# A change to a kernel

A Trainium2 kernel in raw Bass. Each change is traced through the code before it is run; then its result is given, and at the end why.

## The inputs

From the reference program:

~~~python
D_MODEL = 1024
BATCH = 1
SEQ = 256
DEPTH = 2
DEC_BATCH = 1
DEC_SEQ = 512
PAST_LEN = 128
GRID_W = 64
N_MIXERS = 2
EXPAND = 2
BRANCH_WIDTH = EXPAND * D_MODEL
SSD_HEAD_DIM = 64
SSD_HEADS = BRANCH_WIDTH // SSD_HEAD_DIM
SSD_GROUPS = 4
SSD_STATE = 128
SSD_CONV = 5
SSD_CHUNK = 128
SSD_CONV_DIM = BRANCH_WIDTH + 2 * SSD_GROUPS * SSD_STATE
NA_HEAD_DIM = 64
NA_HEADS = BRANCH_WIDTH // NA_HEAD_DIM
NA_KH = 8
NA_KW = 16
MEM_TOKENS = 256
MEM_HEADS = 4
MEM_HEAD_DIM = D_MODEL // MEM_HEADS
MEM_WIDTH = MEM_HEADS * MEM_HEAD_DIM
MIX_WIDTH = BRANCH_WIDTH + MEM_WIDTH
SSD_IN = MIX_WIDTH + SSD_CONV_DIM + 2 * SSD_HEADS + MEM_WIDTH
NA_IN = MIX_WIDTH + 3 * BRANCH_WIDTH + MEM_WIDTH
N_SSD_LAYERS = (DEPTH + 1) // 2
N_NA_LAYERS = DEPTH // 2
EPS = 1e-6
kernel_name = 'hybrid_ssd_natten_memory_encoder'
_drawn_inputs = setup_inputs
def setup_inputs(seed: int = 0) -> dict:
    key = jax.random.key(seed)
    ks = jax.random.split(key, 20)
    f32 = jnp.float32
    def nrm(k, shape, scale):
        return jax.random.normal(k, shape, f32) * scale
    def dt_bias(k):
        dt = jnp.exp(jax.random.uniform(k, (N_SSD_LAYERS, SSD_HEADS), f32,
                                        np.log(1e-3), np.log(1e-1)))
        return dt + jnp.log(-jnp.expm1(-dt))
    def a_log(k):
        return jnp.log(jax.random.uniform(k, (N_SSD_LAYERS, SSD_HEADS), f32, 1.0, 16.0))
    return {
        'x_prompt': nrm(ks[0], (BATCH, SEQ, D_MODEL), 1.0),
        'x_sample': nrm(ks[1], (DEC_BATCH, DEC_SEQ, D_MODEL), 1.0),
        'mem_prompt': nrm(ks[2], (BATCH, MEM_TOKENS, D_MODEL), 1.0),
        'mem_sample': nrm(ks[3], (DEC_BATCH, MEM_TOKENS, D_MODEL), 1.0),
        'pre_g': 1.0 + nrm(ks[4], (DEPTH, D_MODEL), 0.02),
        'post_g': 1.0 + nrm(ks[5], (DEPTH, D_MODEL), 0.02),
        'mem_g': 1.0 + nrm(ks[6], (DEPTH, D_MODEL), 0.02),
        'w_mem_kv': nrm(ks[7], (DEPTH, D_MODEL, 2 * MEM_WIDTH), D_MODEL ** -0.5),
        'w_out': nrm(ks[8], (DEPTH, MIX_WIDTH, D_MODEL), MIX_WIDTH ** -0.5),
        'ssd_w_in': nrm(ks[9], (N_SSD_LAYERS, D_MODEL, SSD_IN), D_MODEL ** -0.5),
        'ssd_conv_w': nrm(ks[10], (N_SSD_LAYERS, SSD_CONV, SSD_CONV_DIM), SSD_CONV ** -0.5),
        'ssd_conv_b': nrm(ks[11], (N_SSD_LAYERS, SSD_CONV_DIM), 0.02),
        'ssd_dt_bias_f': dt_bias(ks[12]),
        'ssd_dt_bias_b': dt_bias(ks[13]),
        'ssd_a_log_f': a_log(ks[14]),
        'ssd_a_log_b': a_log(ks[15]),
        'ssd_d': 1.0 + nrm(ks[16], (N_SSD_LAYERS, SSD_HEADS), 0.02),
        'ssd_norm_g': 1.0 + nrm(ks[17], (N_SSD_LAYERS, BRANCH_WIDTH), 0.02),
        'na_w_in': nrm(ks[18], (N_NA_LAYERS, D_MODEL, NA_IN), D_MODEL ** -0.5),
        'na_rpb': nrm(ks[19], (N_NA_LAYERS, NA_HEADS, 2 * NA_KH - 1, 2 * NA_KW - 1), 0.1),
    }
def setup_inputs(seed=0):
    import zlib
    import numpy as np
    out = dict(_drawn_inputs(seed))
    spreads = {}
    factors = {'mem_g': 8.0, 'ssd_d': 14.027, 'ssd_norm_g': 8.413, 'na_rpb': 22.668}
    for name, (base, spread) in spreads.items():
        noise = np.random.default_rng([zlib.crc32(name.encode()), seed]).standard_normal(out[name].shape)
        drawn = base * np.exp(spread * noise) if base else spread * noise
        out[name] = jnp.asarray(drawn.astype(out[name].dtype))
    for name, factor in factors.items():
        out[name] = (out[name] * factor).astype(out[name].dtype)
    return out
~~~

## The kernel

This version passes the check below. Parts that the changes do not touch are left out, as marked.

~~~python
from contextlib import ExitStack
import concourse.bass as bass
from concourse import mybir
P = 128
D = 1024
KC = D // P
NP_, NS = 256, 512
T = NP_ + NS
NT = T // P
MIX = 3072
INNER = 2048
CONV = 3072
# ... lines 13 to 23 left out
class Count:
    def __init__(self, start=0):
        self.base, self.k, self.start, self.per = 0, start, start, None
    def enter(self, i, per):
        self.at, self.per, self.base = self.k, per, i * per
# ... lines 29 to 36 left out
class Chain:
    def __init__(self, eng, sem, start=0):
        self.eng, self.sem, self.n = eng, sem, Count(start)
    def add(self, ins):
        ins.then_inc(self.sem, 1)
        self.n.next()
        return self.n.value
    def wait(self, value=None):
        self.eng.wait_ge(self.sem, self.n.value if value is None else value)
# ... lines 46 to 48 left out
def encoder_kernel(nc, x_prompt, x_sample, mem_prompt, mem_sample, pre_g, post_g, mem_g, w_mem_kv, w_out,
# ... lines 50 to 52 left out
    with ctx:
        ctx.enter_context(nc.allow_non_contiguous_dma(reason="small constants"))
        def sb(name, shape, dt=F32):
            return ctx.enter_context(nc.sbuf_tensor(name, shape, dt))
        def sem(name):
            return ctx.enter_context(nc.semaphore(name))
# ... lines 59 to 62 left out
        acc = sb("acc", [P, NT, D])
        ident, mask_u, mask_l, ones = (sb(n, [P, P]) for n in ("ident", "mask_u", "mask_l", "ones"))
        eps = sb("eps", [P, 1])
        rssd = sb("rssd", [P, NT])
        NR, TAIL = 25032, 1352
        phases = iter(range(9))
        bank = [ctx.enter_context(nc.psum_tensor(f"bank{i}", [P, 512], F32)) for i in range(8)]
        DB, A = bank[0:2], bank[2:8]
        class Region:
            def __init__(self, phase, size=NR):
                self.at, self.size = 0, size
                self.R = phase.enter_context(nc.sbuf_tensor(f"R{next(phases)}", [P, size], F32))
# ... lines 75 to 94 left out
        raw_landed = [sem("raw_landed0"), sem("raw_landed1")]
        w_ready, unit_done = sem("w_ready"), sem("unit_done")
        half_done, dense_free = sem("half_done"), sem("dense_free")
        out_done, out_added = sem("out_done"), sem("out_added")
        mix_ready = sem("mix_ready")
        passed, constants = sem("passed"), sem("constants")
        dve_c, act_c, pool_c = sem("dve_c"), sem("act_c"), sem("pool_c")
# ... lines 102 to 110 left out
        def load_unit(sp, src, dims):
            s = U["sp"].k % 2
            dst = Wraw[:, s, :].rearrange("p (k c) -> p k c", k=dims)
            sp.wait_ge(w_ready, U["sp"].value + 1)
            settle(sp)
            sp.dma_start(dst, src).then_inc(raw_landed[s], 16)
            U["sp"].next()
        def load_f(sp, w, col):
            load_unit(sp, w.rearrange("(k p) c -> p k c", p=P)[:, :, col], KC)
# ... lines 120 to 123 left out
        def split_unit(pool):
# ... lines 125 to 129 left out
            pool.tensor_scalar(Wh[:, s, :], Wraw[:, s, :], 1.0, 1.0, ALU.mult, ALU.mult).then_inc(pool_c, 1)
# ... lines 131 to 160 left out
        def act_take(act, fns, units=1, between=None):
            u, h, hd = U["act"], HF["act"], HD["act"]
            for n, fn in enumerate(fns):
# ... lines 164 to 172 left out
                fn(DB[h.k % 2]).then_inc(dense_free, 1)
                h.next()
        def take_spans(act, dst, func=ACT.Copy, scale=1.0):
# ... lines 176 to 178 left out
        def pe_out_tiles(pe, tiles, mix=MIXED):
# ... lines 180 to 206 left out
        def dve_out_tiles(dve, half, tiles, then=None, first=False):
            u, o, od = U["dve"], OF["dve"], OD["dve"]
            for i in tiles:
                dst = acc[:, i, half * 512:(half + 1) * 512]
# ... lines 211 to 216 left out
                if first:
                    dve.tensor_copy(dst, A[4 + o.k % 2][:, :]).then_inc(out_added, 1)
                else:
                    dve.tensor_tensor(dst, A[4 + o.k % 2][:, :], dst, ALU.add).then_inc(out_added, 1)
# ... lines 221 to 241 left out
        def setup():
            def sync(sp):
                pass
            def gpsimd(pool):
# ... lines 246 to 250 left out
                c.add(pool.memset(ones[:, :], 1.0))
                c.link(pool.memset(eps[:, :], EPS))
                c.add(pool.affine_select(out=ident[:, :], in_=ident[:, :], compare_op=ALU.not_equal, fill=1.0,
# ... lines 254 to 263 left out
                act.sem_inc(dense_free, 2)
                act.wait_ge(constants, 1)
            def vector(dve):
                dve.sem_inc(out_added, 2)
# ... lines 268 to 275 stand in the diff
                    sem(f"{name}_{x}") for x in ("sums", "roots", "normed", "turned", "hi", "lo"))
            def act_root(self, act, cols):
                act.activation(self.sd[:, cols], self.ss[:, cols], ACT.Sqrt, scale=1.0 / D, bias=eps[:, 0:1])\
                    .then_inc(self.roots, 1)
            def act_sums(self, act, junk, ready=None, then=None, each=False):
                n = len(self.tiles)
                for i, x in enumerate(self.tiles):
                    if ready is not None:
# ... lines 284 to 287 left out
                    if each:
                        act.wait_ge(self.sums, i + 1)
                        self.act_root(act, slice(i, i + 1))
                    if then is not None:
                        then(i)
                if not each:
                    act.wait_ge(self.sums, n)
                    self.act_root(act, slice(0, n))
            def act_turned(self, act, i):
                for half in range(2):
                    act.wait_ge(self.turned, 2 * i + half + 1)
                    k = slice(4 * half, 4 * half + 4)
                    act.activation(self.where(self.H[0], k, i), self.src(i, half), ACT.Copy).then_inc(self.hi, 1)
            def src(self, i, half):
                b = self.banks[(2 * i + half) % len(self.banks)][:, :]
                if self.where.rows is None or self.where.rows(i) is None:
# ... lines 304 to 308 left out
            def dve_roots(self, dve, c):
                n = len(self.tiles)
                dve.wait_ge(self.roots, 1)
                c.link(dve.reciprocal(self.r[:, 0:n], self.sd[:, 0:n]))
# ... lines 313 to 320 stand in the diff
                    dve.wait_ge(self.hi, 2 * i + half + 1)
                    dve.tensor_tensor(self.where(self.H[1], k, i), self.src(i, half),
                                      self.where(self.H[0], k, i).bitcast(F32), ALU.subtract).then_inc(self.lo, 1)
            def pe(self, pe, i):
                pe.wait_ge(self.normed, i + 1)
                n = len(self.banks)
                for half in range(2):
                    if 2 * i + half >= n:
                        pe.wait_ge(self.lo, 2 * i + half - n + 1)
                    for k in range(4):
                        kk = 4 * half + k
                        mm = pe.transpose(self.banks[(2 * i + half) % n][:, k * P:(k + 1) * P],
                                          self.xn[i % 2][:, kk * P:(kk + 1) * P], ident[:, :])
                    mm.then_inc(self.turned, 1)
            def pe_end(self, pe):
                pe.wait_ge(self.lo, 2 * len(self.tiles))
        class Part:
            def __init__(self, sync, gpsimd, scalar, vector, tensor):
                self.sync, self.gpsimd, self.scalar, self.vector, self.tensor = sync, gpsimd, scalar, vector, tensor
        def run_block(*parts):
            with nc.Block() as block:
                @block.sync
                def _(sp):
# ... lines 344 to 346 left out
                def _(pool):
# ... lines 348 to 350 left out
                def _(act):
# ... lines 352 to 354 left out
                def _(dve):
# ... lines 356 to 358 left out
                def _(pe):
# ... lines 360 to 372 left out
        def tensor_at(name, at, shape, dt):
            with ExitStack() as own:
                if at:
                    own.enter_context(nc.sbuf_tensor(name + "_at", [P, at], F32))
                return own.enter_context(nc.sbuf_tensor(name, shape, dt))
        class Next:
            def begins(self, part):
                self.mem_norm, self.load_mem, self.load_mem_gain, self.mem_sums, self.mem_roots = (
                    part.mem_norm, part.load_mem, part.load_mem_gain, part.mem_sums, part.mem_roots)
        class Places:
            def __init__(self, phase):
                self.mix = tensor_at("M_last", 0, [P, 3, T], F32R)
                self.r = Region(phase, NR - 2 * KC * 512)
            def __call__(self, at, *dims):
                self.r.at = at
                return self.r(*dims)
        class ValueBlock:
            def __init__(self, place):
                self.tiles = [place(3840 + 512 * i, 512) for i in range(8)] + [place(9200 + 512 * i, 512) for i in range(2)]
# ... lines 392 to 398 stand in the diff
                              .rearrange("(k p) c -> p k c", p=P), 2)
# ... lines 400 to 406 stand in the diff
                for _ in range(4):
                    U["act"].next()
                for t in range(NT):
                    if t < NT - 1:
# ... lines 411 to 413 left out
                    act.activation(self.tiles[t], self.banks[t][:, :], ACT.Copy).then_inc(self.taken, 1)
# ... lines 415 to 437 left out
        def memory_phase(phase, L, pre=None, place=None, ssd=None):
            w_in = (ssd_w_in if L == 0 else na_w_in)[0]
            q_col, z_col = (S_Q if L == 0 else N_QM), INNER
            wkv = w_mem_kv[L]
            if L == 0:
# ... lines 443 to 445 left out
                small = [r(10) for _ in range(3)]
                nmax, psum_, pinv = r(NT), r(NT), r(NT)
                pre.window(r)
                xn = xx = [r(D), r(D)]
                gain = r(D)
                mem_all = r(4, D)
                mem = [mem_all[:, i, :] for i in range(4)]
            else:
# ... lines 454 to 456 left out
                small = [place(8192 + 10 * i, 10) for i in range(3)]
                nmax, psum_, pinv = (place(8222 + NT * i, NT) for i in range(3))
                mem = [place(o, D) for o in (8240, 9264, 10288, 12864)]
                gain, post_gain = place(2048, D), place(0, D)
                xn, xx = [place(15488, D), place(3072, D)], [place(15488, D), place(11328, D)]
                macc, res = mem[0:2], mem[2:4]
                post = [place(15424 + NT * i, NT) for i in range(3)]
            with ExitStack() as kv_only:
                Mem_h, Mem_l = (kv_only.enter_context(nc.sbuf_tensor(f"Mem_{x}{L}", [P, KC, 512], F32R)) for x in "hl")
            with ExitStack() as heads:
                qm, zm, pT, gated = (heads.enter_context(nc.sbuf_tensor(f"{x}{L}", [P, 2, T], F32))[:, :, :]
                                     for x in ("qm", "zm", "pT", "gated"))
                prob = heads.enter_context(nc.sbuf_tensor(f"prob{L}", [P, NT, 256], F32))
            if L:
                with ExitStack() as after:
                    place.heads = Region(after, 2 * KC * 512 - T)
# ... lines 473 to 479 stand in the diff
                sem(n + x) for x in ("v_done", "v_taken", "scored", "max_ready", "prob_ready", "prob_normed"))
            p_turned, pT_ready, mixed, gate_ready, hi_ready = (
                sem(n + x) for x in ("p_turned", "pT_ready", "mixed", "gate_ready", "hi_ready"))
            stored = sem(n + "stored")
            post_gain_landed, summed, added, post_sums, post_root, post_scaled, x1_stored = (
                sem(n + x) if L else None for x in ("post_gain_landed", "summed", "added", "post_sums", "post_root",
                                                    "post_scaled", "x1_stored"))
            macc_landed, res_landed = ([sem(f"{n}{x}{i}") for i in range(2)] if L else None
                                       for x in ("macc_landed", "res_landed"))
            where = InOrder() if L == 0 else ByColumn()
            def timed(x, q, out):
                if L == 0:
                    return x
                pat = "(r c) -> {} c r" if out else "(c r) -> {} c r"
# ... lines 494 to 502 stand in the diff
            if L == 0:
                order[0:2] = ["k_by_group"] * 2
            for h in range(4):
                order += [f"z{h}"] * 2
                if h < 3:
                    order += ([] if pre is None else [f"pre{h}"]) + [f"q{h + 1}"]
# ... lines 509 to 512 left out
            order += (["v_block"] * 4 if pre is None else ["pre3"]) + ["out3"] * 2
# ... lines 514 to 516 left out
            V_BANK = [A[4], A[5], DB[k_halves % 2], DB[(k_halves + 1) % 2]]
# ... lines 518 to 521 left out
                return unit0 + order.index(f"out{h}")
            def out_unit(h):
                return out_at(h) + 2 + 2
            if pre is not None:
                pre.scheduled(unit0 + len(order), half0 + halves(order), evicted, scored, mixed, stored)
# ... lines 527 to 534 stand in the diff
                    sp.dma_start(macc[i % 2], macc_dram[i * P:(i + 1) * P, :]).then_inc(macc_landed[i % 2], 16)
                def load_res(i):
                    if i >= 2:
# ... lines 538 to 558 stand in the diff
                        sp.dma_start(post_gain, post_g[0:1, :].broadcast_to([P, D])).then_inc(post_gain_landed, 16)
                    if L == 1 and 3 <= u <= 4:
                        load_macc(2 * u - 4)
                        load_macc(2 * u - 3)
                    if L == 1 and 7 <= u <= 10:
# ... lines 564 to 572 stand in the diff
                                  .rearrange("(k p) c -> p k c", p=P), 2)
                if L == 1:
                    for i in range(NT):
                        sp.wait_ge(added, i + 1)
                    sp.dma_start(x1_dram.rearrange("(i p) c -> p i c", p=P), acc[:, :, :]).then_inc(x1_stored, 16)
                def load_head(h, base):
                    for s in range(2):
                        load_f(sp, w_in, slice(base + h * 256 + s * P, base + h * 256 + (s + 1) * P))
                load_head(0, q_col)
                for h in range(4):
                    load_head(h, z_col)
                    if pre is not None and h == 0:
                        sp.wait_ge(x_norm.turned, 2 * NT)
                        pre.sync(sp, None)
                    if pre is not None and h < 3:
# ... lines 588 to 600 left out
                if L == 0:
# ... lines 602 to 604 left out
                    sp.dma_start(macc_dram.rearrange("(i p) c -> p i c", p=P), acc[:, :, :])\
                        .then_inc(stored, 16)
# ... lines 607 to 610 left out
            def scalar(act):
                if L == 0:
                    act.activation(pinv[:, 0:1], eps[:, 0:1], ACT.Sqrt)
                    def landed(i):
                        if i < 3:
                            act.wait_ge((mem_landed[0], second_landed, mem_landed[1])[i], 16)
# ... lines 617 to 623 left out
                def take_group(u, g):
# ... lines 625 to 631 left out
                    act.activation(kT[:, u, 256 * g:256 * g + 256], DB[h.k % 2][:, 0:256], ACT.Copy)\
                        .then_inc(dense_free, 1)
                    h.next()
                def take_v(half):
                    for _ in range(4):
                        U["act"].next()
                    for i, t in enumerate(V_ORDER[half]):
                        if i < 3:
                            act.wait_ge(v_done, 3 * half + i + 1)
                        else:
                            act.wait_ge(unit_done, U["act"].value + 2)
                        act.activation(v_at[t][half], V_BANK[t][:, :], ACT.Copy)\
                            .then_inc(v_taken, 1)
# ... lines 645 to 652 stand in the diff
                        take_k(u)
                        x_norm.act_turned(act, u - 2)
                    for half in range(2):
                        take_v(half)
                else:
                    ss, sd, _ = post
                    for i in range(NT):
# ... lines 660 to 662 left out
                        act.activation(xx[1], acc[:, i, :], ACT.Square, accum_out=ss[:, i:i + 1]).then_inc(post_sums, 1)
# ... lines 664 to 666 left out
                    act.activation(sd, ss, ACT.Sqrt, scale=1.0 / D, bias=eps[:, 0:1]).then_inc(post_root, 1)
# ... lines 668 to 681 left out
                for h in range(4):
                    if h:
# ... lines 684 to 686 left out
                        act.activation(Mh[:, :, :], gated, ACT.Copy).then_inc(hi_ready, 1)
# ... lines 688 to 709 left out
                    act.activation(pT[:, :, 0:NP_], A[3][:, :].rearrange("p (m t) -> p m t", m=2), ACT.Copy)\
                        .then_inc(pT_ready, 1)
                    for m in range(2):
                        act.wait_ge(p_turned, h * 3 + 2 + m)
                        act.activation(pT[:, m, NP_:T], A[4 + m][:, :], ACT.Copy).then_inc(pT_ready, 1)
                    if h < 3:
                        take_q(h + 1, 1)
                def last_high():
                    act.wait_ge(gate_ready, 12)
                    act.wait_ge(unit_done, out_unit(2))
                    act.activation(Mh[:, :, :], gated, ACT.Copy).then_inc(hi_ready, 1)
                if pre is not None:
# ... lines 722 to 725 left out
                    place.v.scalar(act, 0)
                for _ in range(2):
                    U["act"].next()
            def vector(dve):
                c = chain(dve, "dve")
# ... lines 731 to 737 stand in the diff
                        if i % 2:
# ... lines 739 to 745 stand in the diff
                        if i:
                            x_norm.dve_low(dve, i - 1)
                    x_norm.dve_low(dve, NT - 1)
                else:
                    for i in range(NT):
                        dve.wait_ge(macc_landed[i % 2], 16 * (i // 2 + 1))
                        dve.scalar_tensor_tensor(acc[:, i, :], acc[:, i, :], rssd[:, i:i + 1], macc[i % 2],
                                                 ALU.mult, ALU.add).then_inc(summed, 1)
# ... lines 754 to 756 left out
                    for i in range(NT):
                        dve.scalar_tensor_tensor(acc[:, i, :], acc[:, i, :], post[2][:, i:i + 1], post_gain,
                                                 ALU.mult, ALU.mult).then_inc(post_scaled, 1)
                        dve.wait_ge(res_landed[i % 2], 16 * (i // 2 + 1))
                        dve.wait_ge(post_scaled, i + 1)
                        dve.tensor_tensor(acc[:, i, :], acc[:, i, :], res[i % 2], ALU.add).then_inc(added, 1)
                    x_norm.dve_roots(dve, c)
                    dve.wait_ge(gain_landed, 32)
# ... lines 765 to 769 left out
                dve.wait_ge(x_norm.normed, NT)
                if L == 1:
                    dve.wait_ge(x1_stored, 16)
                for h in range(4):
# ... lines 774 to 794 left out
                    dve.tensor_tensor(timed(gated[:, :, 0:NP_], 0, True),
                                      timed(A[0][:, :].rearrange("p (f t) -> p f t", f=2), 0, False),
                                      timed(zm[:, :, 0:NP_], 0, False), ALU.mult).then_inc(gate_ready, 1)
                    for f in range(2):
                        dve.wait_ge(mixed, h * 3 + 2 + f)
                        dve.tensor_tensor(timed(gated[:, f, NP_:T], 1, True), timed(A[1 + f][:, :], 1, False),
                                          timed(zm[:, f, NP_:T], 1, False), ALU.mult).then_inc(gate_ready, 1)
# ... lines 802 to 804 left out
                    if pre is not None:
                        pre.vector(dve, h, "low")
                U["dve"].k = out_at(3)
                for half in range(2):
# ... lines 809 to 815 stand in the diff
                else:
                    mem_norm.pe_end(pe)
                def keys_by_group():
                    w, h = U["pe"], HF["pe"]
                    for g in range(2):
                        if g:
                            mem_norm.pe_end(pe)
                        for u in range(2):
# ... lines 824 to 828 left out
                            for k in range(KC):
                                for i, (y, x) in enumerate(((wh, Mem_h), (wh, Mem_l), (wl, Mem_h))):
                                    mm = pe.matmul(DB[h.k % 2][:, 0:256], y[:, k, :], x[:, k, 256 * g:256 * g + 256],
                                                   start=(k == 0 and i == 0), stop=(k == KC - 1 and i == 2))
                            h.next()
                            if g:
                                mm.then_inc(unit_done, 1)
# ... lines 836 to 842 stand in the diff
                    if order[u] == "k":
                        pe_dense(pe, [(0, 512)], H=(Mem_h, Mem_l))
                    elif u == 0:
                        keys_by_group()
                    if L == 0 and 1 <= u <= NT:
                        x_norm.pe(pe, u - 1)
                pe.wait_ge(out_added, OF["pe"].value + 2)
                for u in range(8):
# ... lines 851 to 855 left out
                    for i, t in enumerate(V_ORDER[half]):
                        tok = slice(t * P, (t + 1) * P)
# ... lines 858 to 876 left out
                for h in range(4):
# ... lines 878 to 912 left out
                    pe.wait_ge(pT_ready, h * 3 + 3)
# ... lines 914 to 935 left out
            def load_mem(sp, i):
                src = (mem_prompt if i < 2 else mem_sample)[0, i % 2 * P:(i % 2 + 1) * P, :]
                sp.dma_start(mem[i], src).then_inc(mem_landed[i // 2], 16)
            def load_mem_gain(sp):
                sp.dma_start(gain, mem_g[1:2, :].broadcast_to([P, D])).then_inc(gain_landed, 16)
            def mem_sums(act):
                mem_norm.act_sums(act, place(0, D), lambda i: act.wait_ge(mem_landed[i // 2], 32) if i % 2 == 0 else None)
            def mem_roots(dve, c):
                dve.wait_ge(gain_landed, 16)
# ... lines 945 to 948 left out
        class Prelude:
            def __init__(self):
                self.cst = [sem(f"g_const{i}") for i in range(3)]
                (self.cw_turned, self.dt_steps, self.dt_dve, self.dt_pe, self.acs_stored, self.ab_landed,
                 self.conv_done, self.silu_done, self.zeroed, self.pads_set, self.padded) = (
                    sem("g_" + x) for x in ("cw_turned", "dt_steps", "dt_dve", "dt_pe", "acs_stored", "ab_landed",
                                            "conv_done", "silu_done", "zeroed", "pads_set", "padded"))
            def window(self, r):
# ... lines 957 to 972 left out
                with ExitStack() as tail:
                    tail.enter_context(nc.sbuf_tensor("heads_room", [P, 2 * KC * 512], F32))
# ... lines 975 to 989 left out
            def load_ab(self, sp, n):
                sp.dma_start(self.ab.rearrange("p d h t -> p d (h t)"),
                             acs_dram.rearrange("(d h) t -> d (h t)", d=2)[:, n * 2 * T:(n + 1) * 2 * T]
                             .unsqueeze(0).broadcast_to([P, 2, 2 * T])).then_inc(self.ab_landed, 16)
            def sync(self, sp, h):
                load_x, load_b, load_c = self.loads(sp)
                if h is None:
# ... lines 997 to 1005 left out
                    for h in range(2):
                        sp.dma_start(self.dcol[64 * h:64 * h + 64, :], ssd_d[0].rearrange("(n h) -> h n", h=2)[h:h + 1, :]
                                     .broadcast_to([64, PAIRS])).then_inc(cst[2], 16)
# ... lines 1009 to 1049 left out
            def scalar(self, act, h, at):
# ... lines 1051 to 1053 left out
                if (h, at) == (0, "z"):
                    act.wait_ge(self.cw_turned, 1)
                    act.activation(self.cw, A[0][:, 0:160], ACT.Copy).then_inc(dt_steps, 1)
# ... lines 1057 to 1075 left out
                elif (h, at) == (2, "z"):
# ... lines 1077 to 1079 left out
                    act.activation(self.acsf[x64, 0:512], A[4][x64, :], ACT.Copy).then_inc(dt_steps, 1)
                    act.activation(self.acsf[x64, 512:T], A[5][x64, 0:256], ACT.Copy).then_inc(dt_steps, 1)
# ... lines 1082 to 1168 left out
            def tensor(self, pe, h):
                stage, a_tok = self.stage, self.a_tok
                if h == 0:
                    pe.wait_ge(self.cst[0], 48)
                    pe.transpose(A[0][:, 0:120], stage[0:120, 0, :], ident[0:120, 0:120])
                    pe.transpose(A[0][:, 120:160], stage[0:40, 1, :], ident[0:40, 0:40]).then_inc(self.cw_turned, 1)
# ... lines 1175 to 1203 left out
        def ssd_phase(phase, pre, nxt, mixes):
# ... lines 1205 to 1218 left out
            ab_landed, conv_done, silu_done, padded, stored = (
                pre.ab_landed, pre.conv_done, pre.silu_done, pre.padded, pre.stored)
            (bt_turned, bc_done, cb_taken, bt_taken, x_turned, x_scaled, states_done, prev_set, carried, seg_ready, seg_exp,
             ab_exp, dec_ready, cs_ready, y_done, gated, hi_ready, sq_done, sq_summed, summed, reduced, rooted,
             expanded) = (
                sem("g_" + x) for x in (
# ... lines 1225 to 1304 left out
            def scalar(act):
# ... lines 1306 to 1315 left out
                for n in range(PAIRS):
# ... lines 1317 to 1347 left out
                    act.activation(prev[:, 1, 3, :], A[3][:, 3 * P:4 * P], ACT.Copy).then_inc(prev_set, 1)
# ... lines 1349 to 1377 left out
                    act.activation(mix(n)[0], y, ACT.Copy, scale=cw[:, n + 144:n + 145]).then_inc(hi_ready, 1)
# ... lines 1379 to 1388 left out
            def vector(dve):
# ... lines 1390 to 1408 left out
                for n in range(PAIRS):
# ... lines 1410 to 1463 left out
                    dve.tensor_tensor(seg, seg, both_heads(cb_l), ALU.mult).then_inc(dec_ready, 1)
# ... lines 1465 to 1490 left out
                    elif out_in(n):
                        U["dve"].k = out_unit(n)
                        dve.wait_ge(dense_free, evicted(dense))
                        if n == 2:
                            dve.wait_ge(stored, 16)
# ... lines 1496 to 1510 left out
                    dve.tensor_tensor(y, y, z, ALU.mult).then_inc(gated, 1)
# ... lines 1512 to 1537 left out
            def tensor(pe):
# ... lines 1539 to 1621 left out
                for half in range(2):
                    for k in range(2):
# ... lines 1624 to 1626 left out
                        nxt.mem_norm.pe(pe, 2 * half + k)
                    pe_out_tiles(pe, (4, 5), last_mix)
            nxt.counts = unit0 + unit_index(PAIRS) + 2, half0 + 2 * dense_index(PAIRS), mix0 + 8
            nxt.stored, nxt.expanded = stored, expanded
            return Part(sync, gpsimd, scalar, vector, tensor)
        def attention_phase(phase, place, begun):
# ... lines 1633 to 1637 left out
            B = [(0, 0, 256, NP_ + 128, NP_ + 64, 0, 3), (0, 256, 256, NP_ + 256, NP_ + 192, 0, 4),
                 (1, 0, 192, NP_, NP_, 256, 2), (1, 192, 192, NP_ + 384, NP_ + 320, 448, 5),
                 (2, 0, 160, 0, 0, 640, 0), (2, 160, 160, 128, 96, 800, 1)]
            S_AT = [0, 256, 512, 704, 896, 1056]
            IN_ORDER = (4, 5, 2, 3, 0, 1)
# ... lines 1643 to 1649 stand in the diff
            ss, sd, rr = (place(8112 + NT * i, NT) for i in range(3))
            PT, Sb, Bm = heads(2, 12, P), heads(2, NSC), heads(2, NM)
            res_a, res_b, res_c = place(4992, 3, D), place(9200, 2, D), place(12096, 1, D)
            res = [res_a[:, i, :] for i in range(3)] + [res_b[:, i, :] for i in range(2)] + [res_c[:, 0, :]]
            gain, junk = place(13120, D), place(14144, D)
            (bm_ready, scored, max_ready, prob_ready, prob_normed, p_turned, pT_ready, pv_done, gated, hi_ready) = (
                sem("n_" + x) for x in (
                    "bm_ready", "scored", "max_ready", "prob_ready", "prob_normed", "p_turned", "pT_ready",
                    "pv_done", "gated", "hi_ready"))
            gain_landed, prompt_gated = sem("n_gain_landed"), sem("n_prompt_gated")
            bias_landed = [sem("n_bias_landed0"), sem("n_bias_landed1")]
            res_landed, squared, rooted, inverted, normed, done, stored, gain_up, done_last = (
                sem("n_" + x) for x in ("res_landed", "squared", "rooted", "inverted", "normed", "done", "stored",
                                        "gain_up", "done_last"))
            GAIN = A[2:4]
            def p_banks(n, h):
                return [A[3], DB[0], DB[1]] if n == LAST and h else A[3 * h:3 * h + 3]
# ... lines 1667 to 1678 left out
            def load_res(sp, part):
                r, i, n = ((res_a, 0, 3), (res_b, 3, 2), (res_c, 5, 1))[part]
                sp.dma_start(r, x1_dram[i * P:(i + n) * P, :].rearrange("(i p) c -> p i c", p=P)).then_inc(res_landed, 16)
            def sync(sp):
                def step(n, a, prev):
# ... lines 1684 to 1707 left out
                    if n == 1:
                        sp.wait_ge(begun.mixed, 12)
                        sp.wait_ge(begun.x1_stored, 16)
                        sp.dma_start(gain, post_g[1:2, :].broadcast_to([P, D])).then_inc(gain_landed, 16)
# ... lines 1712 to 1714 left out
                def end():
# ... lines 1716 to 1719 left out
                    for i in range(NT):
# ... lines 1721 to 1724 left out
                        dst = y_prompt[0, i * P:(i + 1) * P, :] if i < 2 else y_sample[0, (i - 2) * P:(i - 1) * P, :]
                        sp.dma_start(dst, acc[:, i, :]).then_inc(stored, 16)
                    sp.wait_ge(stored, 16 * NT)
                steps(step, end)
            def gpsimd(pool):
# ... lines 1730 to 1768 left out
                def end():
# ... lines 1770 to 1772 left out
                    for i in range(NT - 1):
                        pool.wait_ge(normed, i + 1)
                        pool.tensor_tensor(acc[:, i, :], acc[:, i, :], res[i], ALU.add).then_inc(done, 1)
                steps(step, end)
            def scalar(act):
                def probs(n, h):
                    act.wait_ge(max_ready, n * 2 + (h + 1))
                    for b, (_, _, w, _, _, _, o) in enumerate(B):
                        s = Sb[:, h, S_AT[b]:S_AT[b] + w]
                        i = act.activation(s, s, ACT.Exp, bias=nmax[:, o, h:h + 1],
                                           accum_out=sums[:, o, h:h + 1])
                    i.then_inc(prob_ready, 1)
                def take_pt(n):
                    for h in range(2):
                        act.wait_ge(p_turned, n * 2 + (h + 1))
# ... lines 1788 to 1798 stand in the diff
                def out_units():
                    U["act"].next()
                    U["act"].next()
                def step(n, a, prev):
# ... lines 1803 to 1807 left out
                    if n == LAST:
                        act_take(act, [lambda b: act.activation(kF[:, 0:NP_], b[:, 0:NP_], ACT.Copy),
                                       lambda b: act.activation(kF[:, NP_:T], b[:, 0:NS], ACT.Copy)],
# ... lines 1811 to 1835 left out
                def end():
                    take_pt(LAST)
                    act.wait_ge(pT_ready, 2 * PAIRS)
                    act.wait_ge(gain_landed, 16)
                    for half in range(2):
                        i = act.activation(GAIN[half][:, :], gain[:, half * 512:(half + 1) * 512], ACT.Copy)
                    i.then_inc(gain_up, 1)
                    high(LAST, 1)
                    out_units()
                    for i in range(NT):
# ... lines 1846 to 1848 left out
                        act.activation(junk, acc[:, i, :], ACT.Square, accum_out=ss[:, i:i + 1]).then_inc(squared, 1)
# ... lines 1850 to 1853 left out
            def vector(dve):
# ... lines 1855 to 1872 left out
                def low(n, a):
# ... lines 1874 to 1880 left out
                def scores(n):
                    dve.wait_ge(bm_ready, n + 1)
                    for h in range(2):
                        dve.wait_ge(scored, n * 2 + (h + 1))
                        for b in IN_ORDER:
                            bk, c0, w, _, _, m, o = B[b]
# ... lines 1887 to 1909 left out
                def end():
# ... lines 1911 to 1920 left out
                    dve.wait_ge(gain_up, 1)
                    for _ in range(2):
                        U["dve"].next()
                    def finish(i):
# ... lines 1925 to 1930 left out
                        m.then_inc(normed, 1)
                    for at, (i, half) in enumerate(LAST_TILES):
                        dst = acc[:, i, half * 512:(half + 1) * 512]
                        dve.wait_ge(out_done, OD["dve"].value + at + 1)
                        dve.tensor_tensor(dst, A[4 + at % 2][:, :], dst, ALU.add).then_inc(out_added, 1)
# ... lines 1936 to 1938 left out
                    dve.wait_ge(normed, NT)
                    dve.wait_ge(res_landed, 48)
                    dve.tensor_tensor(acc[:, NT - 1, :], acc[:, NT - 1, :], res[NT - 1], ALU.add).then_inc(done_last, 1)
                steps(step, end)
            def tensor(pe):
                def score(n):
# ... lines 1945 to 1948 left out
                    for b in IN_ORDER:
                        bk, c0, w, q0, k0, _, _ = B[b]
# ... lines 1951 to 1956 left out
                        for h in range(2):
                            f = slice(64 * h, 64 * h + 64)
                            mm = pe.matmul(A[3 * h + bk][:, c0:c0 + w], qF[f, q0:q0 + P], kF[f, k0:k0 + w],
                                           start=True, stop=True)
                            if b == IN_ORDER[-1]:
                                mm.then_inc(scored, 1)
                def turn_p(n):
                    for h in range(2):
# ... lines 1965 to 1972 stand in the diff
                def apply_v(n):
                    pe.wait_ge(pT_ready, n * 2 + 2)
                    pe.wait_ge(values.shifted, 128 * (n // 4 + 1))
                    for b, blk in enumerate(B):
                        o = blk[6]
                        bk, c0 = (0, (o - 2) * P) if o >= 2 else (1, o * P)
                        js = [j for j in range(12) if PTS[j][0] == b]
                        for j in js:
                            t = PTS[j][3]
                            for h in range(2):
                                f = slice(64 * h, 64 * h + 64)
                                at = n % 4 * P + 64 * h
                                mm = pe.matmul(A[bk][f, c0:c0 + P], values.tiles[values.of_unit[t]][:, at:at + 64],
                                               PT[:, h, j, :],
# ... lines 1987 to 2039 left out
        with ExitStack() as phase:
            pre = Prelude()
            memory0 = memory_phase(phase, 0, pre)
            ssd = ssd_phase(phase, pre, nxt, mixes)
# ... lines 2044 to 2069 left out
~~~

## The check

Each version is built for the chip and then run in the instruction-level simulator with its race detector on. The run must end, and the outputs must be finite and agree with the reference within bounds. A version can fail by a data race, a semaphore race, a deadlock, NaN or inf, wrong values, a read of memory that it has not written, or a refusal by the build. The simulator fills memory that was never written with NaN and refuses most reads of bytes that still belong to an earlier tile.

## Change 1, to the kernel above

~~~diff
--- before.py
+++ after.py
@@ -268,8 +268,8 @@
                 dve.wait_ge(constants, 1)
             return Part(sync, gpsimd, scalar, vector, tensor)
         class Norm:
-            def __init__(self, name, tiles, gain, where, xn, small, H=None, banks=A[0:4]):
-                self.banks = banks
+            def __init__(self, name, tiles, gain, where, xn, small, H=None, banks=A[0:4], gain_banks=None):
+                self.banks, self.gain_banks = banks, gain_banks
                 self.tiles, self.gain, self.where, self.xn, self.H = tiles, gain, where, xn, H or (Hh, Hl)
                 self.ss, self.sd, self.r = small
                 self.sums, self.roots, self.normed, self.turned, self.hi, self.lo = (
@@ -313,8 +313,15 @@
             def dve_normed(self, dve, i):
                 if i >= 2:
                     dve.wait_ge(self.turned, 2 * (i - 1))
-                dve.scalar_tensor_tensor(self.xn[i % 2], self.tiles[i], self.r[:, i:i + 1], self.gain,
-                                         ALU.mult, ALU.mult).then_inc(self.normed, 1)
+                if self.gain_banks is None:
+                    dve.scalar_tensor_tensor(self.xn[i % 2], self.tiles[i], self.r[:, i:i + 1], self.gain,
+                                             ALU.mult, ALU.mult).then_inc(self.normed, 1)
+                    return
+                for half, bank in enumerate(self.gain_banks):
+                    cols = slice(half * 512, half * 512 + 512)
+                    n = dve.scalar_tensor_tensor(self.xn[i % 2][:, cols], self.tiles[i][:, cols], self.r[:, i:i + 1],
+                                                 bank[:, :], ALU.mult, ALU.mult)
+                n.then_inc(self.normed, 1)
             def dve_low(self, dve, i):
                 for half in range(2):
                     k = slice(4 * half, 4 * half + 4)
@@ -392,7 +399,7 @@
                 self.tokens = [0, P] + [NP_ + P * i for i in range(4)]
                 self.banks = [A[3], A[4], A[5], A[2], DB[0], DB[1]]
                 self.done, self.taken, self.shifted = (sem("n_v_" + x) for x in ("done", "taken", "shifted"))
-                self.of_unit = [2, 6, 3, 7, 8, 5, 0, 9, 1]
+                self.of_unit = [2, 6, 3, 7, 8, 5, 0, 9, 1, 4]
             def load(self, sp, g):
                 for j in range(4):
                     load_unit(sp, na_w_in[0, j * 256:(j + 1) * 256, N_V + g * 512:N_V + (g + 1) * 512]
@@ -400,7 +407,7 @@
             def shift(self, sp, g):
                 v = self.tiles
                 sp.wait_ge(self.taken, 6 * (g + 1))
-                for dst, low, high, at in ((6, 2, 3, 64), (7, 3, 4, 64), (8, 4, 5, 64), (9, 0, 1, 96)):
+                for dst, low, high, at in ((6, 2, 3, 64), (7, 3, 4, 64), (8, 4, 5, 64), (9, 0, 1, 64)):
                     sp.dma_start(v[dst][0:P - at, :], v[low][at:P, :]).then_inc(self.shifted, 16)
                     sp.dma_start(v[dst][P - at:P, :], v[high][0:at, :]).then_inc(self.shifted, 16)
             def scalar(self, act, g):
@@ -473,7 +480,8 @@
                     place.mix_low = after.enter_context(nc.sbuf_tensor("M_last_low", [P, T], F32R))
             n = f"m{L}_"
             mem_landed = [sem(f"{n}mem_landed{i}") for i in range(2)]
-            second_landed = None if L else sem(n + "second_landed")
+            second_landed, gain_up, row_landed = (None if L else sem(n + x) for x in ("second_landed", "gain_up",
+                                                                                      "row_landed"))
             x_landed = [sem(f"{n}x_landed{i}") for i in range(2)]
             gain_landed = sem(n + "gain_landed")
             v_done, v_taken, scored, max_ready, prob_ready, prob_normed = (
@@ -494,9 +502,9 @@
                 lead = "p f" if len(x.shape) == 3 else "p"
                 return x.rearrange(f"{lead} {pat.format(lead)}", r=(4, 8)[q])
             mem_norm = Norm(n + "nm", mem, gain, InOrder(), xn, small, H=(Mem_h, Mem_l),
-                            banks=A[1:4] if L else A[0:4])
+                            banks=A[1:4] if L else A[0:4], gain_banks=None if L else A[4:6])
             x_norm = Norm(n + "nx", [acc[:, i, :] for i in range(NT)], gain, where, xx,
-                          [s[:, 4:10] for s in small])
+                          [s[:, 4:10] for s in small], gain_banks=None if L else A[4:6])
             group = [0, 0, 1, 1, 1, 1]
             unit0, half0, mix0 = (0, 0, 0) if L == 0 else ssd.counts
             order = ["k"] * 8 + ["v"] * 8 + ["q0"] * 2
@@ -527,8 +535,17 @@
             def sync(sp):
                 if L == 0:
                     sp.dma_start(mem[0], mem_prompt[0, 0:P, :]).then_inc(mem_landed[0], 16)
-                    sp.dma_start(gain, mem_g[0:1, :].broadcast_to([P, D])).then_inc(gain_landed, 16)
+                    load_f(sp, wkv, slice(0, P))
+                    sp.dma_start(gain[0:1, :], mem_g[0:1, :]).then_inc(gain_landed, 16)
                     sp.dma_start(mem[1], mem_prompt[0, P:2 * P, :]).then_inc(second_landed, 16)
+                    sp.dma_start(mem_all[:, 2:4, :], mem_sample[0].rearrange("(i p) c -> p i c", p=P))\
+                        .then_inc(mem_landed[1], 16)
+                    load_f(sp, wkv, slice(P, 2 * P))
+                    sp.dma_start(gain[32:33, :], pre_g[0:1, :]).then_inc(row_landed, 16)
+                    sp.dma_start(acc[:, 0:2, :], x_prompt[0].rearrange("(i p) c -> p i c", p=P))\
+                        .then_inc(x_landed[0], 16)
+                    sp.dma_start(acc[:, 2:6, :], x_sample[0].rearrange("(i p) c -> p i c", p=P))\
+                        .then_inc(x_landed[1], 16)
                 def load_macc(i):
                     if i >= 2:
                         sp.wait_ge(summed, i - 1)
@@ -538,21 +555,15 @@
                         sp.wait_ge(added, i - 1)
                     src = x_prompt[0, i * P:(i + 1) * P, :] if i < 2 else x_sample[0, (i - 2) * P:(i - 1) * P, :]
                     sp.dma_start(res[i % 2], src).then_inc(res_landed[i % 2], 16)
-                for u in range(16):
-                    if L == 0 and u == 2:
-                        sp.dma_start(acc[:, 0:2, :], x_prompt[0].rearrange("(i p) c -> p i c", p=P))\
-                            .then_inc(x_landed[0], 16)
-                        sp.dma_start(acc[:, 2:6, :], x_sample[0].rearrange("(i p) c -> p i c", p=P))\
-                            .then_inc(x_landed[1], 16)
-                    if u == 2:
+                for u in range(0 if L else 2, 16):
+                    if L == 1 and u == 2:
                         sp.wait_ge(mem_norm.normed, 4)
                         sp.dma_start(gain, pre_g[L:L + 1, :].broadcast_to([P, D])).then_inc(gain_landed, 16)
-                        if L == 1:
-                            sp.wait_ge(ssd.stored, 16)
-                            for i in range(2):
-                                load_macc(i)
-                            for i in range(2):
-                                load_res(i)
+                        sp.wait_ge(ssd.stored, 16)
+                        for i in range(2):
+                            load_macc(i)
+                        for i in range(2):
+                            load_res(i)
                     if L == 1 and u == 3:
                         OF["sp"].k += 8 * 2 * NT
                         sp.wait_ge(out_added, OF["sp"].value + 2)
@@ -564,9 +575,6 @@
                         load_res(u - 5)
                     if u < 8:
                         load_f(sp, wkv, slice(u * P, (u + 1) * P))
-                        if L == 0 and u == 0:
-                            sp.dma_start(mem_all[:, 2:4, :], mem_sample[0].rearrange("(i p) c -> p i c", p=P))\
-                                .then_inc(mem_landed[1], 16)
                     else:
                         half, j = (u - 8) // 4, u % 4
                         load_unit(sp, wkv[j * 256:(j + 1) * 256, D + half * 512:D + (half + 1) * 512]
@@ -645,8 +653,8 @@
                 if L == 0:
                     take_group(0, 0)
                     mem_norm.act_turned(act, 2)
+                    mem_norm.act_turned(act, 3)
                     take_group(1, 0)
-                    mem_norm.act_turned(act, 3)
                     x_norm.act_sums(act, mem[0], lambda i: act.wait_ge(x_landed[i // 2], 16) if i in (0, 2) else None,
                                     lambda i: take_group(i // 2, 1) if i in (1, 3) else None, each=True)
                     for u in range(2, 8):
@@ -731,7 +739,7 @@
                 if pre is not None:
                     pre.vector(dve, c, None)
                 if L == 0:
-                    dve.wait_ge(gain_landed, 16)
+                    dve.wait_ge(gain_up, 1)
                     for i in range(4):
                         mem_norm.dve_root(dve, c, i)
                         mem_norm.dve_normed(dve, i)
@@ -739,7 +747,7 @@
                             mem_norm.dve_low(dve, i - 1)
                             mem_norm.dve_low(dve, i)
                 if L == 0:
-                    dve.wait_ge(gain_landed, 32)
+                    dve.wait_ge(gain_up, 2)
                     for i in range(NT):
                         x_norm.dve_root(dve, c, i)
                         x_norm.dve_normed(dve, i)
@@ -809,7 +817,19 @@
                     dve_out(dve, (half,), None if pre is None else lambda k: pre.tap(2 * half + k))
                 U["dve"].k, HF["dve"].k = unit0 + len(order), half0 + halves(order)
             def tensor(pe):
+                def warm(count):
+                    for _ in range(count):
+                        pe.transpose(DB[0][:, 0:P], ident[:, :], ident[:, :])
+                def broadcast_gain(row):
+                    pe.wait_ge(row_landed if row else gain_landed, 16)
+                    for half in range(2):
+                        mm = pe.matmul(A[4 + half][:, :], ones[row:row + 1, :],
+                                       gain[row:row + 1, half * 512:half * 512 + 512], start=True, stop=True)
+                    mm.then_inc(gain_up, 1)
                 if L == 0:
+                    warm(8)
+                    broadcast_gain(0)
+                    warm(10)
                     for i in range(2):
                         mem_norm.pe(pe, i)
                     pe.wait_ge(mem_norm.lo, 4)
@@ -836,7 +856,10 @@
                             else:
                                 mm.then_inc(half_done, 1)
                                 HD["pe"].next()
-                                mem_norm.pe(pe, 2 + u)
+                            if g == u == 0:
+                                mem_norm.pe(pe, 2)
+                                mem_norm.pe(pe, 3)
+                                broadcast_gain(32)
                     w.next()
                     w.next()
                 for u in range(8):
@@ -1643,7 +1666,9 @@
             NSC, NM = 1216, 960
             PTS = [(0, 0, 128, 1), (0, 128, 128, 3), (1, 0, 128, 3), (1, 128, 128, 4),
                    (2, 0, 128, 0), (3, 64, 128, 5), (4, 0, 128, 6), (5, 32, 128, 8),
-                   (2, 128, 64, 2), (3, 0, 64, 4), (4, 128, 32, 8), (5, 0, 32, 7)]
+                   (2, 128, 64, 2), (3, 0, 64, 9), (4, 128, 32, 8), (5, 0, 32, 7)]
+            TURNS = [(S_AT[b] + k0, w) for b, k0, w, _ in PTS[:8]] + [(S_AT[2] + 128, 128), (S_AT[4] + 128, 64)]
+            SHORT = [(8, 0, 64, 0), (9, 64, 128, 0), (10, 0, 32, P), (11, 32, 64, P)]
             mask = place(8240, NM)
             gs, gq = place(15488, 2, 2, 256), place(11328, 2, 2, 192)
             nmx, nmax, sums, rinv = (place(8064 + 2 * NT * i, NT, 2) for i in range(4))
@@ -1788,11 +1813,9 @@
                         bk = p_banks(n, h)
                         act.activation(PT[:, h, 0:4, :], bk[0][:, :].rearrange("p (j q) -> p j q", q=P), ACT.Copy)
                         act.activation(PT[:, h, 4:8, :], bk[1][:, :].rearrange("p (j q) -> p j q", q=P), ACT.Copy)
-                        act.activation(PT[0:64, h, 8:10, :],
-                                       bk[2][0:64, 0:256].rearrange("p (j q) -> p j q", q=P), ACT.Copy)
-                        act.activation(PT[0:32, h, 10:12, :],
-                                       bk[2][0:32, 256:512].rearrange("p (j q) -> p j q", q=P), ACT.Copy)\
-                            .then_inc(pT_ready, 1)
+                        for j, r0, r1, c0 in SHORT:
+                            i = act.activation(PT[r0:r1, h, j, :], bk[2][r0:r1, c0:c0 + P], ACT.Copy)
+                        i.then_inc(pT_ready, 1)
                 def high(n, a):
                     act.wait_ge(gated, n + 1)
                     act.activation(last_hi[a] if n >= LAST - 1 else Mh[:, a, :], y, ACT.Copy).then_inc(hi_ready, 1)
@@ -1965,8 +1988,7 @@
                         pe.wait_ge(prob_normed, n * 2 + (h + 1))
                         if h and n < LAST:
                             pe.wait_ge(out_added, OF["pe"].value + 2)
-                        for j, (b, k0, w, _) in enumerate(PTS):
-                            at = S_AT[b] + k0
+                        for j, (at, w) in enumerate(TURNS):
                             mm = pe.transpose(p_banks(n, h)[j // 4][0:w, (j % 4) * P:(j % 4 + 1) * P],
                                               Sb[:, h, at:at + w], ident[:, :])
                         mm.then_inc(p_turned, 1)
~~~

### Trace

1. Hunks in diff order.
 - `Norm.__init__` takes `gain_banks`.
 - `dve_normed` gains a path of two 512-column halves that reads PSUM.
 - `of_unit` gains a tenth entry, 4.
 - `shift` moves tile 9 from `at` 96 to 64.
 - Semaphores `gain_up` and `row_landed` are added for L=0.
 - Both L=0 norms take `A[4:6]` as gain banks.
 - SP loads single gain rows (partitions 0 and 32), units 0 and 1, and x early. Its loop starts at 2, and the L=0 wait on `mem_norm.normed` goes.
 - ACT takes tile 3's turn before `take_group(1, 0)`.
 - DVE waits on `gain_up`.
 - PE gains `warm`, `broadcast_gain` and a new place for `mem_norm.pe(3)`.
 - In attention, `PTS[9]` names unit 9, `TURNS` has 10 transposes, and `SHORT` gives four partial copies into `PT`.

2. Gain rows: who writes them? `gain[0:1, :]` is written with `gain_landed` 16, and `gain[32:33, :]` with `row_landed` 16. PE waits on the matching one. The matmul takes `ones[row:row+1, :]` (K=1, M=128) and 512 columns, so `A[4]` and `A[5]` each get one full 2 KiB bank, with lhsT and rhs both starting at partition 0 or both at 32. The product of 1.0 and the gain broadcasts the row to all 128 partitions. Row starts at 0 and 32 are legal tile rows. The operands are legal.

3. Can the two row tiles meet in one bank? The Trainium skill's PSUM page warns that matmuls of different row tiles in one bank collide. Between `broadcast_gain(0)` and `broadcast_gain(32)`, PE waits `mem_norm.normed` 3 and 4. DVE posts those after `gain_up` 1, which rides on the first broadcast's last matmul. That matmul is therefore complete, and the lines close it.

4. Does the second broadcast overwrite gain still being read? `mem_norm.pe(3)` waits `normed >= 4`, and `n.then_inc(self.normed, 1)` sits on the second half of tile 3, the last read of the memory gain. DVE then needs `gain_up` 2 before the x norm. Only PE increments `gain_up`, and its second increment comes after that wait, so the wait for 1 can be met only by the first.

5. Is `A[4]` or `A[5]` reused before the x norm ends? The first later use printed is `V_BANK`. `x_norm.pe(u - 1)` at u=6 waits `normed >= 6`, before the value loop. The last gain read is finished by then. The key matmuls use `DB`, and both norms turn into `A[0:4]`. No overlap.

6. DVE operand check: in0 is SBUF, in1 is one PSUM bank, the scalar is `[P, 1]` in SBUF, and the output is fp32 SBUF. One PSUM tensor input is allowed. Halves 0:512 and 512:1024 cover 1024 columns. The increment is on the second instruction of a strict FIFO engine, so it follows both halves.

7. `xn = xx` is shared between the norms. Can `x_norm.dve_normed(0)` overwrite `xn[0]` before the transposes of tile 2? On DVE, `dve_low` of tiles 2 and 3 comes first and waits `hi` up to 8. ACT posts those after `turned` 8. Both buffers have been read.

8. Does the new order hang? PE order is dense(0,0), pe(2), pe(3), broadcast 32, dense(1,0). pe(2) waits `lo` 1 and 2, and pe(3) waits `lo` 3 and 4; `pe.wait_ge(mem_norm.lo, 4)` already stood. DVE does normed(2) then normed(3), which needs `turned` 4, already reached, before low(2). ACT runs `take_group(0, 0)`, turned(2), turned(3), `take_group(1, 0)`, which matches PE. In group 1, `pe_end` waits `lo` 8, met by DVE from those turns. No cycle.

9. SP: units 0 and 1 wait `w_ready` as `value + 1`, the same two first waits as before, and the loop resumes at 2, so 16 units still load. `mem_landed[1]` still gets one 16. `x_landed[0]` and `[1]` get 16 each. The removed wait guarded only the reload of `gain`, which now lands in a separate row. Writing `acc` early meets no printed earlier user. Later `x_norm.act_sums` uses `mem[0]` as junk after ACT's turned(3), which implies normed 4. The L=1 branch keeps its wait and loads.

10. `warm(8)` reads `ident` at once into `DB[0]`, and `ones` follows. Is PE ordered after the Pool writes? Setup shows constants waits for ACT and DVE. PE's setup body and the block composition are left out, so no missing order can be shown. `broadcast_gain(0)` waits only for the gain DMA, so it leans on the same unseen order. The `DB[0]` writes precede the dense ones on the same engine, and ACT reads only after the dense signals.

11. Attention, `TURNS[8]` = (512+128, 128) = columns 640:768. Block 2 spans 512:704 and block 3 starts at 704, so rows 0:64 hold block 2's columns 128:192 and rows 64:128 hold block 3's 0:64. `TURNS[9]` = (896+128, 64) = 1024:1088: rows 0:32 are block 4's 128:160, and rows 32:64 are block 5's 0:32, since `S_AT[5]` is 1056. They go to bank 2 at columns 0:128 and 128:256, where `SHORT` reads them at 0 and P, each row range written. Starts 0 and 64 with sizes of at most 64, and start 32 with size 32, stay legal.

12. Do the value rows match? Piece 9: `of_unit[9]` = 4, token start NP_+256, so rows 64:128 are sample tokens 320:384. Block 3 starts at `NP_ + 320`, which agrees. Piece 11: unit 7 is tile 9, and with `at` 64 its rows 0:64 are tokens 64:128, so rows 32:64 are 96:128. Block 5 starts at 96, which agrees. Piece 8 uses tile 3 rows 0:64 (128:192 of the sample), and piece 10 uses tile 1 rows 0:32 (128:160). `shift` still issues eight DMAs, 128 per group, as `apply_v` waits. Unit 4's tile 8 remains built but is unused by the pieces.

13. `apply_v` contracts all 128 rows of `PT[:, h, j, :]`. The unwritten rows must be zero: now 64:128 for j=8, 0:64 for j=9, 32:128 for j=10, and 0:32 plus 64:128 for j=11. The zeroing of `PT` is in left-out lines. Formerly rows 64:128 of j=8,9 and 32:128 of j=10,11 had to be zero. A fill of the full partition range covers the new rows, and a fill of only those rows would leave 0:64 of j=9 unfilled. The printed lines do not decide which. No new copy writes outside its own rows.

14. Weighing: the banks, counts and index arithmetic close. The riskiest new accesses are the contraction over `PT[0:64, h, 9, :]` and PE's immediate read of `ident`, both resting on left-out lines. Among the printed accesses the riskiest is the overwrite of `A[4:6]`, closed by `mem_norm.pe(3)` waiting `normed` 4. No printed line yields a fault, so a pass is forecast, with unfilled rows of `PT` or a setup race as the remaining risk.

Verdict before the run: it passes the check (chance of passing: 80 in 100).

### Result

The version passed the check. It also gave the right result on a Trainium2 chip.

## Why change 1 passed

A near version failed with a semaphore race:

~~~text
SemaphoreRace: PE (I-7227) waits for semaphore $134 m0_gain_landed >= 16, which can be met by SP (I-56) (incremented it to 16) and also by SP (I-62) (incremented it to 32): on hardware the wait may pass after either.
~~~

From that version to this one:

~~~diff
--- before.py
+++ after.py
@@ -481,5 +481,6 @@
             n = f"m{L}_"
             mem_landed = [sem(f"{n}mem_landed{i}") for i in range(2)]
-            second_landed, gain_up = (None if L else sem(n + x) for x in ("second_landed", "gain_up"))
+            second_landed, gain_up, row_landed = (None if L else sem(n + x) for x in ("second_landed", "gain_up",
+                                                                                      "row_landed"))
             x_landed = [sem(f"{n}x_landed{i}") for i in range(2)]
             gain_landed = sem(n + "gain_landed")
@@ -507,5 +508,4 @@
             group = [0, 0, 1, 1, 1, 1]
             unit0, half0, mix0 = (0, 0, 0) if L == 0 else ssd.counts
-            WARM = 20
             order = ["k"] * 8 + ["v"] * 8 + ["q0"] * 2
             if L == 0:
@@ -542,5 +542,5 @@
                         .then_inc(mem_landed[1], 16)
                     load_f(sp, wkv, slice(P, 2 * P))
-                    sp.dma_start(gain[32:33, :], pre_g[0:1, :]).then_inc(gain_landed, 16)
+                    sp.dma_start(gain[32:33, :], pre_g[0:1, :]).then_inc(row_landed, 16)
                     sp.dma_start(acc[:, 0:2, :], x_prompt[0].rearrange("(i p) c -> p i c", p=P))\
                         .then_inc(x_landed[0], 16)
@@ -818,6 +818,9 @@
                 U["dve"].k, HF["dve"].k = unit0 + len(order), half0 + halves(order)
             def tensor(pe):
+                def warm(count):
+                    for _ in range(count):
+                        pe.transpose(DB[0][:, 0:P], ident[:, :], ident[:, :])
                 def broadcast_gain(row):
-                    pe.wait_ge(gain_landed, 16 * (row // 32 + 1))
+                    pe.wait_ge(row_landed if row else gain_landed, 16)
                     for half in range(2):
                         mm = pe.matmul(A[4 + half][:, :], ones[row:row + 1, :],
@@ -825,7 +828,7 @@
                     mm.then_inc(gain_up, 1)
                 if L == 0:
+                    warm(8)
                     broadcast_gain(0)
-                    for _ in range(WARM):
-                        pe.transpose(DB[0][:, 0:P], ident[:, :], ident[:, :])
+                    warm(10)
                     for i in range(2):
                         mem_norm.pe(pe, i)
~~~

The easiest place to break was the pair of gain-row loads. The old code held SP at `sp.wait_ge(mem_norm.normed, 4)` before its second `gain_landed` increment. By then DVE had passed its wait for 16. Change 1 drops that wait for L=0 and puts both row DMAs in flight early.

What keeps it right is the separate semaphore: `sp.dma_start(gain[32:33, :], pre_g[0:1, :]).then_inc(row_landed, 16)`, with PE waiting on `row_landed if row else gain_landed`. Each semaphore then has one increment and one wait value.

The near version sent both rows to `gain_landed`, and PE waited for `16 * (row // 32 + 1)`, which is 16 for row 0. The message names that wait and two SP increments, I-56 to 16 and I-62 to 32, likely the row 0 and row 32 loads. The rule is in the message, and the Trainium skill's DMA page agrees: two DMAs in flight on one semaphore can fill each other's count, so a wait for 16 can pass before the first row has landed.

The reused banks hold too: `mem_norm.pe(pe, 3)` waits for `normed` 4 before `broadcast_gain(32)` overwrites `A[4:6]`.

The trace in hindsight. The forecast was right. Step 2 touched the decisive place, "PE waits on the matching one", but never asked what sharing one semaphore would do.

Step 9 is false in "The removed wait guarded only the reload of `gain`": it also kept the second `gain_landed` increment behind the consumer's wait for 16.

Step 12 is false in "Unit 4's tile 8 remains built but is unused by the pieces": piece 3, `(1, 128, 128, 4)`, names unit 4, and `of_unit[4]` is 8.

Steps 3, 4 and 8 close bank reuse and order correctly. Steps 10 and 13 rested on left-out lines. The clean check settles, for this version, the doubts over `ident` and `ones` on PE and over unwritten `PT` rows.

To carry over. When a change removes a wait between two DMAs that increment one semaphore, check whether that wait kept the second increment behind the consumer's first wait; if it did, look for separate semaphores or another order.
